# A change to a kernel

A Trainium2 kernel in raw Bass. Each change is traced through the code before it is run; then its result is given, and at the end why.

## The inputs

From the reference program:

~~~python
D_MODEL = 1024
BATCH = 1
SEQ = 2048
DEPTH = 1
CHUNK = 64
Q_BLOCK = 128
N_MEM = 256
EPS = 1e-6
ROPE_THETA = 500000.0
SB_HEADS = 8
SB_HEAD_DIM = D_MODEL // 16
SB_WIDTH = SB_HEADS * SB_HEAD_DIM
DF_HEADS = 4
DF_QK_DIM = D_MODEL // 32
DF_V_DIM = 2 * DF_QK_DIM
DF_WIDTH = DF_HEADS * DF_V_DIM
DF_ROT_DIMS = DF_QK_DIM // 4
MEM_HEADS = 4
MEM_HEAD_DIM = D_MODEL // 16
MEM_WIDTH = MEM_HEADS * MEM_HEAD_DIM
MIX_WIDTH = SB_WIDTH + DF_WIDTH + MEM_WIDTH
PROJ_SIZES = (SB_WIDTH, SB_WIDTH, SB_WIDTH, SB_WIDTH,
              2 * DF_HEADS * DF_QK_DIM, 2 * DF_HEADS * DF_QK_DIM,
              DF_WIDTH, DF_WIDTH,
              MEM_WIDTH, MEM_WIDTH)
PROJ_WIDTH = sum(PROJ_SIZES)
kernel_name = 'hymba_stickbreak_diffattn_memxattn_block'
_drawn_inputs = setup_inputs
def setup_inputs(seed: int = 0) -> dict:
    key = jax.random.key(seed)
    ks = jax.random.split(key, 12)
    f32 = jnp.float32
    x = jax.random.normal(ks[0], (BATCH, SEQ, D_MODEL), f32)
    mem = jax.random.normal(ks[1], (BATCH, N_MEM, D_MODEL), f32)
    offset = jax.random.randint(ks[2], (BATCH, 1), 0, 4096, dtype=jnp.int32)
    positions = (offset + jnp.arange(SEQ, dtype=jnp.int32)[None, :]).astype(jnp.int32)
    w_in = jax.random.normal(ks[3], (DEPTH, D_MODEL, PROJ_WIDTH), f32) * D_MODEL ** -0.5
    w_mem_kv = jax.random.normal(ks[4], (DEPTH, D_MODEL, 2 * MEM_WIDTH), f32) * D_MODEL ** -0.5
    w_out = jax.random.normal(ks[5], (DEPTH, MIX_WIDTH, D_MODEL), f32) * MIX_WIDTH ** -0.5
    g_pre = 1.0 + 0.02 * jax.random.normal(ks[6], (DEPTH, D_MODEL), f32)
    g_post = 1.0 + 0.02 * jax.random.normal(ks[7], (DEPTH, D_MODEL), f32)
    g_mem = 1.0 + 0.02 * jax.random.normal(ks[8], (DEPTH, D_MODEL), f32)
    g_subln = 1.0 + 0.02 * jax.random.normal(ks[9], (DEPTH, DF_V_DIM), f32)
    df_lambda = 0.1 * jax.random.normal(ks[10], (DEPTH, 4, DF_QK_DIM), f32)
    return {'x': x, 'mem': mem, 'positions': positions, 'w_in': w_in, 'w_mem_kv': w_mem_kv,
            'w_out': w_out, 'g_pre': g_pre, 'g_post': g_post, 'g_mem': g_mem,
            'g_subln': g_subln, 'df_lambda': df_lambda}
def setup_inputs(seed=0):
    import zlib
    import numpy as np
    out = dict(_drawn_inputs(seed))
    spreads = {}
    factors = {'g_post': 4.056, 'g_mem': 8.0, 'g_subln': 5.688, 'df_lambda': 4.744}
    for name, (base, spread) in spreads.items():
        noise = np.random.default_rng([zlib.crc32(name.encode()), seed]).standard_normal(out[name].shape)
        drawn = base * np.exp(spread * noise) if base else spread * noise
        out[name] = __import__('jax').numpy.asarray(drawn.astype(out[name].dtype))
    for name, factor in factors.items():
        out[name] = (out[name] * factor).astype(out[name].dtype)
    return out
~~~

## The kernel

This version passes the check below. Parts that the changes do not touch are left out, as marked.

~~~python
from contextlib import ExitStack
import math
import numpy as np
import concourse.bass as bass
from concourse import mybir
F32 = mybir.dt.float32
F32R = mybir.dt.float32r
BF16 = mybir.dt.bfloat16
I32 = mybir.dt.int32
ACT = mybir.ActivationFunctionType
ALU = mybir.AluOpType
AXX = mybir.AxisListType.X
P = 128
D = 1024
S = 2048
DC = D // P
SB = S // P
TQ = 512
NT = S // TQ
NMEM = 256
EPS = 1e-6
HD = 64
SB_H, DF_H, M_H = 8, 4, 4
DQ = 32
V_W = (SB_H + DF_H) * HD
WIDE, NARROW = 256, 128
N_V, N_G = V_W // WIDE, D // WIDE
C_SB = N_V + N_G
C_MK = C_SB + SB_H
C_M = C_MK + 4
C_DF = C_M + M_H // 2
NEG = -1e30
Z_MAX = 44.0
THETA = 500000.0
LAMBDA_INIT = 0.8 - 0.6 * math.exp(-0.3 * 0)
SB_STEPS = [(t, kb, max(0, kb - 4 * t)) for t in range(NT) for kb in range(4 * t + 4)]
N_ST = len(SB_STEPS)
SB_LAST = {t: max(i for i, s in enumerate(SB_STEPS) if s[0] == t) for t in range(NT)}
SB_MULS = [i for i, s in enumerate(SB_STEPS) if s[1] > 0]
DF_STEPS = [(t, kb, max(0, kb - 4 * t), m) for t in range(NT) for kb in range(4 * t + 4) for m in range(2)]
N_DF = len(DF_STEPS)
DF_UNITS = []
for _t in range(NT):
    DF_UNITS += [("max", _t, j, m, c, min(TQ, (4 * _t + j + 1) * P - c * TQ))
                 for j in range(4) for m in range(2) for c in range(_t + 1)]
    DF_UNITS += [("row", _t, 0, m, 0, 0) for m in range(2)]
N_UN = len(DF_UNITS)
def df_unit_range(t):
    idx = [u for u, x in enumerate(DF_UNITS) if x[1] == t]
    return idx[0], idx[-1] + 1
def df_order(final):
    out = [("u", u) for u in range(*df_unit_range(0))]
    step = 0
# ... lines 54 to 72 left out
DF_ORDER = {final: df_order(final) for final in (False, True)}
def build(nc, x, mem, positions, w_wide, w_narrow, w_out, g_pre, g_post, g_mem, g_subln,
          df_lambda, const_sq, const_col, out):
    ctx = ExitStack()
    with ctx:
        def sb(name, shape, dt, stack=ctx):
            return stack.enter_context(nc.sbuf_tensor(name, shape, dt))
        def sem(name):
            return ctx.enter_context(nc.semaphore(name))
        def dram(name, shape):
            return nc.dram_tensor(name, shape, F32, kind="Internal").ap()
# ... lines 84 to 88 left out
        negtri = sb("negtri", [P, P], F32R)
        rotperm = sb("rotperm", [P, P], F32)
        ident_b = sb("ident_b", [P, P], BF16)
        sb_mask = sb("sb_mask", [P, P], BF16)
# ... lines 93 to 100 left out
        ring = sb("ring", [P, 6, TQ], F32)
        v1 = sb("v1", [P, SB, HD + 1], F32)
        acc = sb("acc", [P, 2, 4, HD], F32)
        ps = ctx.enter_context(nc.psum_tensor("ps", [P, 8, 512], F32))
# ... lines 105 to 118 left out
                sb_s = sb("sb_s", [P, S], F32R, a)
                sb_ma = sb("sb_ma", [P, S], F32R, a)
                sb_mb = sb("sb_mb", [P, S], F32R, a)
# ... lines 122 to 150 left out
        def w_hi(cols, dc):
            return w_hl[:, dc * cols:(dc + 1) * cols]
        def w_lo(cols, dc):
            return w_hl[:, (DC + dc) * cols:(DC + dc + 1) * cols]
        def raw(cols, dc):
            return w_raw[:, dc * cols:(dc + 1) * cols]
# ... lines 157 to 160 left out
        def col(k, u, n=1):
            return small[:, 8 + 8 * k + 4 * u:8 + 8 * k + 4 * u + n]
# ... lines 163 to 169 left out
        pos_in, trig_ch, trig_val, trig_out = sem("pos_in"), sem("trig_ch"), sem("trig_val"), sem("trig_out")
        sp_ps, sp_act, sp_dve = sem("sp_ps"), sem("sp_act"), sem("sp_dve")
        sb_z, sb_e, sb_ln, sb_sp, sb_hi, sb_lo, sb_cum, sb_w, sb_o, sb_acc, sb_ch = (
            sem("sb_" + n) for n in ("z", "e", "ln", "sp", "hi", "lo", "cum", "w", "o", "acc", "ch"))
# ... lines 174 to 200 left out
        def _(sp):
# ... lines 202 to 208 left out
            def load_x(t, u):
                sp.dma_start(xb[:, u, :], x[bass.ts(t, P), :]).then_inc(x_in[u], 16)
# ... lines 211 to 230 left out
            def store_gates(c):
                for b in range(8):
                    sp.wait_ge(vg_ok, c * 8 + (N_V * 8 + 8 + b + 1))
                    for r in range(2):
                        s = (2 * b + r) * P
                        sp.dma_start(gate_scr[s:s + P, bass.ts(c, WIDE)],
                                     ring[:, b % 2, r * WIDE:(r + 1) * WIDE]).then_inc(vg_out[b % 2], 16)
# ... lines 238 to 274 left out
            def differential(h, final):
                for n in range(NT):
                    sp.wait_ge(df_t1, 1 + h * NT + n)
                    sp.wait_ge(df_t2, 1 + h * NT + n)
                    sp.dma_start(w_raw[:, DC * NARROW:].rearrange("p (q s) -> p q s", q=2)[:, 0, :],
                                 rot_scr[0, :, n * TQ:(n + 1) * TQ]).then_inc(df_cs, 16)
                    sp.dma_start(w_raw[:, DC * NARROW:].rearrange("p (q s) -> p q s", q=2)[:, 1, :],
                                 rot_scr[1, :, n * TQ:(n + 1) * TQ]).then_inc(df_cs, 16)
                    if n == 0:
                        sp.wait_ge(df_o, 1 + h * N_DF)
                        sp.dma_start(v1[:, :, 0:HD], v_rows[h + SB_H]).then_inc(df_v, 16)
                if not final:
                    sp.wait_ge(w_lo_ok, h * DC + (C_DF + 1) * DC)
                    sp.dma_start(w_raw_n, w_narrow[h + (C_DF + 1 - C_SB)]).then_inc(w_raw_in, 16)
                for t in range(NT):
                    sp.wait_ge(df_yok, h * NT + (t + 1))
# ... lines 291 to 298 left out
            def load_y(t, u):
                sp.dma_start(yb[:, u, :], y_scr[bass.ts(t, P), :]).then_inc(o_in[u], 16)
                sp.dma_start(gb[:, u, :], gate_scr[bass.ts(t, P), :]).then_inc(o_in[u], 16)
            def load_xr(t, u):
                sp.dma_start(xr[:, u, :], x[bass.ts(t, P), :]).then_inc(o_xr[u], 16)
            def store(t, u):
                sp.wait_ge(o_fin, t + 1)
                sp.dma_start(out[bass.ts(t, P), :], ob[:, u, :]).then_inc(o_out[u], 16)
# ... lines 307 to 321 left out
        def _(pe):
            pe.wait_ge(const_ok, 8)
            def transposes(t, u, free):
                pe.wait_ge(h_rows, t + 1)
                for dc in range(DC):
                    if dc % 4 == 0 and free is not None:
                        pe.wait_ge(ht_lo_ok, free + (dc // 4 + 1))
                    mm = pe.transpose(ps[:, 2 * u + dc // 4, (dc % 4) * P:(dc % 4 + 1) * P],
                                      hb[:, u, dc * P:(dc + 1) * P], ident[:])
                mm.then_inc(ht_ps, 1)
# ... lines 332 to 337 left out
            with pe.Fori(0, N_V + N_G) as c:
                for b in range(8):
# ... lines 340 to 351 left out
                    mm.then_inc(vg_ps, 1)
            def project(c, n, bank, done):
                for dc in range(DC):
                    if n == 0:
                        pe.wait_ge(w_lo_ok, c * DC + (dc + 1))
                    cols = slice(n * TQ, (n + 1) * TQ)
                    pe.matmul(ps[:, bank, :], w_hi(NARROW, dc), ht_hi[:, dc, cols], start=(dc == 0), stop=False)
                    pe.matmul(ps[:, bank, :], w_hi(NARROW, dc), ht_lo[:, dc, cols], start=False, stop=False)
                    mm = pe.matmul(ps[:, bank, :], w_lo(NARROW, dc), ht_hi[:, dc, cols], start=False, stop=(dc == DC - 1))
                    if n == NT - 1 and dc < DC - 1:
                        mm.then_inc(w_free, 1)
                mm.then_inc(done, 1)
            def sb_scores(h, i):
                t, kb, j0 = SB_STEPS[i]
                if kb == 0:
                    pe.wait_ge(sp_act, h * 12 + 3 * (t + 1))
                    pe.wait_ge(sp_dve, h * 8 + 2 * (t + 1))
                if i >= 4:
                    pe.wait_ge(sb_w, h * N_ST + (i - 3))
                z = ps[:, i % 4, j0 * P:TQ]
                cols = slice(t * TQ + j0 * P, (t + 1) * TQ)
                diag = kb >= 4 * t
                pe.matmul(z, sb_s[:, kb * P:(kb + 1) * P], sb_ma[:, cols], start=True, stop=False)
                mm = pe.matmul(z, sb_s[:, kb * P:(kb + 1) * P], sb_mb[:, cols], start=False, stop=True)
                if diag:
                    mm = pe.matmul(ps[:, i % 4, j0 * P:(j0 + 1) * P], ident_b[:], sb_mask[:], start=False, stop=True,
                                   skip_group_check=True)
                mm.then_inc(sb_z, 1)
            def sb_sums(h, i):
                j0 = SB_STEPS[i][2]
                pe.wait_ge(sb_lo, h * N_ST + (i + 1))
                for part in (sp_hi, sp_lo):
                    mm = pe.matmul(ps[:, i % 4, j0 * P:TQ], negtri[:], part[:, i % 2, j0 * P:TQ], start=False, stop=True,
                                   skip_group_check=True)
                mm.then_inc(sb_cum, 1)
            def sb_values(h, i):
                t, kb, j0 = SB_STEPS[i]
                if i == 0:
                    pe.wait_ge(sb_v, h * 16 + 16)
                pe.wait_ge(sb_acc, 1 + h * N_ST + max(0, i - 1))
                pe.wait_ge(sb_w, h * N_ST + (i + 1))
                for j in range(j0, 4):
                    mm = pe.matmul(ps[:, 4 + i % 2, j * (HD + 1):(j + 1) * (HD + 1)], ring[:, 3 + i % 2, j * P:(j + 1) * P],
                                   v1[:, kb, :], start=True, stop=True)
                mm.then_inc(sb_o, 1)
            pe.wait_ge(vg_ok, 8 * (N_V + N_G + 1))
            def stick(h, final):
                for n in (1, 2):
                    if n == 2:
                        pe.wait_ge(sp_act, h * 12 + 3)
                        pe.wait_ge(sp_dve, h * 8 + 2)
                    project(h + C_SB, n, 6 + n % 2, sp_ps)
                for i in range(N_ST + 4):
                    if i == 2:
                        pe.wait_ge(sp_act, h * 12 + 6)
                        pe.wait_ge(sp_dve, h * 8 + 4)
                        project(h + C_SB, 3, 7, sp_ps)
                    if i == N_ST and not final:
                        project(h + (C_SB + 1), 0, 6, sp_ps)
                    if i < N_ST:
                        sb_scores(h, i)
                    if 3 <= i < N_ST + 3:
                        sb_sums(h, i - 3)
                    if i >= 4:
                        sb_values(h, i - 4)
            project(C_SB, 0, 6, sp_ps)
            pe.wait_ge(sb_zero, 1)
            with pe.Fori(0, SB_H - 1) as h:
                stick(h, False)
            stick(SB_H - 1, True)
            for b in range(2):
                pe.wait_ge(mm_h, b + 1)
                for dc in range(DC):
                    if dc % 4 == 0 and b == 1:
                        pe.wait_ge(mm_lo, dc // 4 + 1)
# ... lines 427 to 522 left out
            def df_values(h, i):
                t, kb, j0, m = DF_STEPS[i]
                if i == 0:
                    pe.wait_ge(df_v, h * 16 + 16)
                if kb == 0 and m == 0:
                    pe.wait_ge(df_fin, 1 + h * NT + max(0, t - 1))
                pe.wait_ge(df_e, h * N_DF + (i + 1))
                for j in range(j0, 4):
                    mm = pe.matmul(ps[:, 4 + 2 * (t % 2) + m, j * (HD + 1):(j + 1) * (HD + 1)], ring[:, i % 3, j * P:(j + 1) * P],
                                   v1[:, kb, :], start=(kb == 0 and j == 0), stop=(kb == 4 * t + j), skip_group_check=True)
                mm.then_inc(df_o, 1)
# ... lines 534 to 560 left out
            def out_transposes(t, u, free):
                pe.wait_ge(o_yg, t + 1)
                for dc in range(DC):
                    if dc % 4 == 0 and free is not None:
                        pe.wait_ge(o_tlo, free + (dc // 4 + 1))
                    mm = pe.transpose(ps[:, 2 * u + dc // 4, (dc % 4) * P:(dc % 4 + 1) * P],
                                      yb[:, u, dc * P:(dc + 1) * P], ident[:])
                mm.then_inc(o_tps, 1)
            def out_products(t, u, free):
                pe.wait_ge(o_tlo, t * 2 + 2)
                for g in range(2):
                    if free is not None:
                        pe.wait_ge(o_n, free + (g + 1))
                    dst, cols = ps[:, 4 + 2 * u + g, :], slice(g * 512, (g + 1) * 512)
                    for dc in range(DC):
                        pe.matmul(dst, yt_hi[:, u, dc, :], wo_hi[:, dc, cols], start=(dc == 0), stop=False)
                        pe.matmul(dst, yt_hi[:, u, dc, :], wo_lo[:, dc, cols], start=False, stop=False)
                        mm = pe.matmul(dst, yt_lo[:, u, dc, :], wo_hi[:, dc, cols], start=False, stop=(dc == DC - 1))
                    mm.then_inc(o_ps, 1)
# ... lines 580 to 594 left out
        def _(act):
            act.preload_act_table_set("natural_log_exp_and_others")
            def split_hi(c, cols, dc, free, whole=False):
                if dc == 0:
                    act.wait_ge(w_raw_in, c * 16 + 16)
                if free is not None:
                    done, value = free
                    if dc < DC - 1 and not whole:
                        act.wait_ge(w_free, c * (DC - 1) + (dc + 1 - (DC - 1)))
                    else:
                        act.wait_ge(done, value)
                nc.scalar.activation(w_hi(cols, dc), raw(cols, dc), ACT.Copy).then_inc(w_hi_ok, 1)
            def rsqrt_of(var, ln, y0, var_ok, n, ln_ok, y0_ok):
                act.wait_ge(var_ok, n)
                nc.scalar.activation(ln, var, ACT.Ln).then_inc(ln_ok, 1)
                act.wait_ge(ln_ok, n)
                nc.scalar.activation(y0, ln, ACT.Exp, scale=-0.5).then_inc(y0_ok, 1)
            def norm_square(t, u):
                act.wait_ge(x_in[u], (t - u) * 8 + 16)
                act.wait_ge(ht_ps, 1 + t - 1) if not isinstance(t, int) or t >= 2 else None
                nc.scalar.activation(hb[:, u, :], xb[:, u, :], ACT.Square, accum_out=col(0, u)).then_inc(x_sq, 1)
            def norm_hi(t, u):
                act.wait_ge(ht_ps, 1 + t + 1)
                for g in range(2):
                    nc.scalar.activation(ht_hi[:, 4 * g:4 * g + 4, bass.ts(t, P)],
                                         ps[:, 2 * u + g, :].rearrange("p (c s) -> p c s", c=4), ACT.Copy).then_inc(ht_hi_ok, 1)
            act.wait_ge(lam_ch, 2)
            nc.scalar.activation(small[:, 2:4], small[:, 4:6], ACT.Exp).then_inc(lam_e, 1)
            norm_square(0, 0)
            rsqrt_of(col(1, 0), col(2, 0), col(3, 0), x_var, 1, x_ln, x_y0)
# ... lines 625 to 645 left out
            def vg_last(c):
                return (vg_ps, c * 8)
            with act.Fori(0, N_V) as c:
                for b in range(8):
# ... lines 650 to 653 left out
                    act.wait_ge(vg_ps, c * 8 + (b + 1))
                    nc.scalar.activation(ring[:, b % 2, :], ps[:, b, :], ACT.Copy).then_inc(vg_ok, 1)
            def gates(c, cols):
                for b in range(8):
                    if b == 7:
                        for dc in range(DC):
                            split_hi(c + (N_V + 1), cols, dc, (vg_ps, c * 8 + (N_V * 8 + 8)), whole=cols == NARROW)
                    act.wait_ge(vg_ok, c * 8 + (N_V * 8 + 8 + b - 1))
                    act.wait_ge(vg_ps, c * 8 + (N_V * 8 + b + 1))
                    nc.scalar.activation(ring[:, 2 + b % 2, :], ps[:, b, :], ACT.Exp, scale=-1.0).then_inc(vg_e, 1)
            with act.Fori(0, N_G - 1) as c:
                gates(c, WIDE)
            gates(N_G - 1, NARROW)
            def sb_exp_z(h, i):
                j0 = SB_STEPS[i][2]
                if i >= 3:
                    act.wait_ge(sb_lo, h * N_ST + (i - 2))
                act.wait_ge(sb_z, h * N_ST + (i + 1))
                nc.scalar.activation(ring[:, i % 3, j0 * P:], ps[:, i % 4, j0 * P:], ACT.Exp).then_inc(sb_e, 1)
            def sb_log(h, i):
                j0 = SB_STEPS[i][2]
                act.wait_ge(sb_e, h * N_ST + (i + 1))
                nc.scalar.activation(ring[:, i % 3, j0 * P:], ring[:, i % 3, j0 * P:], ACT.Ln, bias=1.0).then_inc(sb_ln, 1)
            def sb_exp_w(h, i):
                j0 = SB_STEPS[i][2]
                if i >= 2:
                    act.wait_ge(sb_o, 1 + h * N_ST + (i - 1))
                act.wait_ge(sb_cum, h * N_ST + (i + 1))
                nc.scalar.activation(ring[:, 3 + i % 2, j0 * P:], ps[:, i % 4, j0 * P:], ACT.Exp).then_inc(sb_w, 1)
            act.wait_ge(trig_out, 32)
            for q in range(2):
                act.wait_ge(vg_out[q], 1 + 32 * 4 * (N_V + N_G))
            def sb_stack_hi(h, n):
                cols = slice(n * TQ, (n + 1) * TQ)
                act.wait_ge(sp_ps, h * NT + (n + 1))
                nc.scalar.activation(sb_ma[0:HD, cols], ps[0:HD, 6 + n % 2, :], ACT.Copy, scale=HD ** -0.5).then_inc(sp_act, 1)
                nc.scalar.activation(sb_s[HD:P, cols], ps[HD:P, 6 + n % 2, :], ACT.Copy).then_inc(sp_act, 1)
                nc.scalar.activation(sb_ma[HD:P, cols], ps[0:HD, 6 + n % 2, :], ACT.Copy, scale=HD ** -0.5).then_inc(sp_act, 1)
            def stick(h, final):
                for n in (1, 2):
                    sb_stack_hi(h, n)
                for i in range(N_ST + 3):
                    if i == 2:
                        sb_stack_hi(h, 3)
                    if i < N_ST:
                        sb_exp_z(h, i)
                    if 1 <= i <= N_ST:
                        sb_log(h, i - 1)
                    if i == N_ST and not final:
                        sb_stack_hi(h + 1, 0)
                    if i >= 3:
                        sb_exp_w(h, i - 3)
                    if 4 <= i < 4 + DC:
                        split_hi(h + (C_SB + 1), NARROW, i - 4, (sp_ps, h * NT + NT))
            sb_stack_hi(0, 0)
            with act.Fori(0, SB_H - 1) as h:
                stick(h, False)
            stick(SB_H - 1, True)
            for b in range(2):
                act.wait_ge(mm_in, 32 + 16 * b)
                if b:
                    act.wait_ge(mm_ps, 1)
                nc.scalar.activation(mem_h, mem_x, ACT.Square, accum_out=col(0, b)).then_inc(mm_sq, 1)
                rsqrt_of(col(1, b), col(2, b), col(3, b), mm_ch, 5 * b + 1, mm_ln, mm_y0) if b == 0 else None
                if b:
                    act.wait_ge(mm_ch, 6)
                    nc.scalar.activation(col(2, 1), col(1, 1), ACT.Ln).then_inc(mm_ln, 1)
                    act.wait_ge(mm_ln, 2)
                    nc.scalar.activation(col(3, 1), col(2, 1), ACT.Exp, scale=-0.5).then_inc(mm_y0, 1)
                act.wait_ge(mm_ps, b + 1)
                for g in range(2):
                    nc.scalar.activation(mt_hi[:, 4 * g:4 * g + 4, b * P:(b + 1) * P],
                                         ps[:, g, :].rearrange("p (c s) -> p c s", c=4), ACT.Copy).then_inc(mm_hi, 1)
            for k in range(4):
                for dc in range(DC):
                    split_hi(C_MK + k + 1, NARROW, dc, (mm_kv, k + 1))
                act.wait_ge(mm_kv, k + 1)
                if k < 2:
                    nc.scalar.activation(km_hi[:, k, :], ps[:, 2 + k, 0:NMEM], ACT.Copy).then_inc(mm_ka, 1)
                else:
                    nc.scalar.activation(vm[:, :, (k - 2) * P:(k - 1) * P], ps[:, 2 * k:2 * k + 2, 0:P], ACT.Copy).then_inc(mm_ka, 1)
            for p in range(2):
                for n in range(NT):
                    act.wait_ge(m_pj, p * NT + n + 1)
                    nc.scalar.activation(qm_hi[:, n * TQ:(n + 1) * TQ], ps[:, 6 + n % 2, :], ACT.Copy, scale=HD ** -0.5).then_inc(m_qhi, 1)
                for i in range(SB + 1):
                    if i < SB:
# ... lines 741 to 747 left out
                    if i >= 1:
                        k = i - 1
                        act.wait_ge(m_t, p * SB + k + 1)
                        act.wait_ge(m_o, max(0, p * SB + k - 1))
                        nc.scalar.activation(ring[:, 2 + k % 2, :], ps[:, 4 + k % 2, :], ACT.Copy).then_inc(m_pt, 1)
                    if 4 <= i < 4 + DC:
                        split_hi(C_M + p + 1, NARROW, i - 4, (m_pj, (p + 1) * NT))
            def df_place_hi(h, n):
                cols = slice(n * TQ, (n + 1) * TQ)
                if n >= 2:
                    act.wait_ge(df_pl_d, h * 16 + 4 * (n - 1))
                    act.wait_ge(df_lo, h * NT + (n - 1))
                act.wait_ge(df_x2, h * NT + (n + 1))
                nc.scalar.activation(hi_tmp[:, n % 2, :], ring[:, 4 + n % 2, :], ACT.Copy).then_inc(df_hi, 1)
                act.wait_ge(df_hi, h * NT + (n + 1))
                for m in range(2):
                    for r in (0, 2 * DQ):
                        k0 = 2 * DQ + m * DQ
                        nc.scalar.activation(df_s[m][r:r + DQ, cols], hi_tmp[k0:k0 + DQ, n % 2, :].bitcast(F32), ACT.Copy).then_inc(df_pl_a, 1)
            def df_exp(h, i):
                j0 = DF_STEPS[i][2]
                act.wait_ge(df_o, 1 + h * N_DF + max(0, i - 2))
                act.wait_ge(df_z, h * N_DF + (i + 1))
                nc.scalar.activation(ring[:, i % 3, j0 * P:], ps[:, i % 2, j0 * P:], ACT.Exp, scale=DQ ** -0.5).then_inc(df_e, 1)
            def differential(h, final):
                for n in range(NT + 1):
                    if n < NT:
# ... lines 775 to 777 left out
                        act.wait_ge(df_pj, h * NT + (n + 1))
                        nc.scalar.activation(ring[:, n % 2, :], ps[:, 2 + n % 2, :], ACT.Copy).then_inc(df_x, 1)
                    if n >= 1:
                        df_place_hi(h, n - 1)
                for what, k in DF_ORDER[final]:
# ... lines 783 to 788 left out
                    if what == "w":
                        act.wait_ge(wo_in[k % 2], 16 * (k // 2 + 1))
                        nc.scalar.activation(wo_hi[:, k, :], w_raw[:, (k % 2) * D:(k % 2 + 1) * D], ACT.Copy).then_inc(wo_hi_ok, 1)
            with act.Fori(0, DF_H - 1) as h:
                differential(h, False)
            differential(DF_H - 1, True)
            def out_hi(t, u, free):
                act.wait_ge(o_tps, t + 1)
                if free is not None:
                    act.wait_ge(o_ps, free)
                for g in range(2):
                    nc.scalar.activation(yt_hi[:, u, 4 * g:4 * g + 4, :],
                                         ps[:, 2 * u + g, :].rearrange("p (c s) -> p c s", c=4), ACT.Copy).then_inc(o_thi, 1)
            def out_square(t, u, free):
                if free is not None:
                    act.wait_ge(o_out[u], free)
                    act.wait_ge(o_fin, t - 1)
                for g in range(2):
                    act.wait_ge(o_ps, t * 2 + (g + 1))
                    nc.scalar.activation(ob[:, u, g * 512:(g + 1) * 512], ps[:, 4 + 2 * u + g, :], ACT.Square,
                                         accum_out=col(g, u)).then_inc(o_sq, 1)
                rsqrt_of(col(2, u), col(3, u), col(4, u), o_var, t + 1, o_ln, o_y0)
# ... lines 811 to 823 left out
        def _(dve):
            def split_lo(c, cols, dc):
                dve.wait_ge(w_hi_ok, c * DC + (dc + 1))
                nc.vector.tensor_tensor(w_lo(cols, dc), raw(cols, dc), w_hi(cols, dc).bitcast(F32), ALU.subtract).then_inc(w_lo_ok, 1)
            def newton(var, y0, tmp, y, chain, n):
                nc.vector.tensor_tensor(tmp, y0, y0, ALU.mult).then_inc(chain, 1)
                dve.wait_ge(chain, n + 1)
                nc.vector.tensor_tensor(tmp, tmp, var, ALU.mult).then_inc(chain, 1)
                dve.wait_ge(chain, n + 2)
                nc.vector.tensor_scalar(tmp, tmp, -0.5, 1.5, ALU.mult, ALU.add).then_inc(chain, 1)
                dve.wait_ge(chain, n + 3)
                nc.vector.tensor_tensor(y, tmp, y0, ALU.mult).then_inc(chain, 1)
                dve.wait_ge(chain, n + 4)
# ... lines 837 to 847 left out
            def norm_var(t, u):
                dve.wait_ge(x_sq, t + 1)
                nc.vector.tensor_scalar(col(1, u), col(0, u), 1.0 / D, EPS, ALU.mult, ALU.add).then_inc(x_var, 1)
            def norm_rows(t, u):
                dve.wait_ge(x_y0, t + 1)
                newton(col(1, u), col(3, u), col(4, u), col(5, u), x_nr, t * 4)
                nc.vector.scalar_tensor_tensor(out=hb[:, u, :], in0=xb[:, u, :], scalar=col(5, u), in1=gpre_b[:],
                                               op0=ALU.mult, op1=ALU.mult).then_inc(h_rows, 1)
            def norm_lo(t, u):
                for g in range(2):
                    dve.wait_ge(ht_hi_ok, t * 2 + (g + 1))
                    rows = (slice(None), slice(4 * g, 4 * g + 4), bass.ts(t, P))
                    nc.vector.tensor_tensor(ht_lo[rows], ps[:, 2 * u + g, :].rearrange("p (c s) -> p c s", c=4),
                                            ht_hi[rows].bitcast(F32), ALU.subtract).then_inc(ht_lo_ok, 1)
            norm_var(0, 0)
            norm_rows(0, 0)
            dve.wait_ge(lam_e, 1)
            nc.vector.tensor_tensor(small[:, 6:7], small[:, 2:3], small[:, 3:4], ALU.subtract).then_inc(sb_ch, 1)
            dve.wait_ge(sb_ch, 3)
            nc.vector.tensor_scalar(lam, small[:, 6:7], LAMBDA_INIT, None, ALU.add).then_inc(sb_ch, 1)
# ... lines 868 to 888 left out
            dve.wait_ge(trig_ch, 2)
            nc.vector.tensor_scalar(turns[:], turns[:], magic, None, ALU.subtract).then_inc(trig_ch, 1)
            dve.wait_ge(trig_ch, 3)
            for k, (part, base) in enumerate(((c1, ang), (c2, red), (c3, red))):
# ... lines 893 to 916 left out
                    dve.wait_ge(vg_ch, c * 16 + (2 * b + 2))
                    nc.vector.tensor_tensor(ring[:, b % 2, :], ps[:, b, :], e, ALU.mult).then_inc(vg_ok, 1)
            with dve.Fori(0, N_G - 1) as c:
                gates(c, WIDE)
            gates(N_G - 1, NARROW)
            def sb_softplus(h, i):
                j0 = SB_STEPS[i][2]
                dve.wait_ge(sb_ln, h * N_ST + (i + 1))
                sp_ = ring[:, i % 3, j0 * P:]
                nc.vector.scalar_tensor_tensor(out=sp_, in0=sp_, scalar=Z_MAX, in1=ps[:, i % 4, j0 * P:],
                                               op0=ALU.min, op1=ALU.max).then_inc(sb_sp, 1)
                if i >= 2:
                    dve.wait_ge(sb_cum, h * N_ST + (i - 1))
                dve.wait_ge(sb_sp, h * N_ST + (i + 1))
                nc.vector.tensor_copy(sp_hi[:, i % 2, j0 * P:], sp_).then_inc(sb_hi, 1)
            def sb_add(h, i):
                t, kb, j0 = SB_STEPS[i]
                o = ps[:, 4 + i % 2, 0:4 * (HD + 1)].rearrange("p (j d) -> p j d", j=4)[:, j0:, :]
                a = acc[:, t % 2, j0:, :]
                dve.wait_ge(sb_o, 1 + h * N_ST + (i + 1))
                if kb == 0:
                    dve.wait_ge(sb_yout[t % 2], 1 + h * 32 + (16 if t >= 2 else 0))
                    nc.vector.tensor_copy(a, o[:, :, 0:HD]).then_inc(sb_acc, 1)
                    return
                dve.wait_ge(sb_acc, 1 + h * N_ST + i)
                nc.vector.scalar_tensor_tensor(out=a, in0=o[:, :, HD:HD + 1].broadcast_to((P, 4 - j0, HD)), scalar=-1.0, in1=a,
                                               op0=ALU.add, op1=ALU.mult).then_inc(sb_ch, 1)
                dve.wait_ge(sb_ch, h * len(SB_MULS) + (5 + SB_MULS.index(i)))
                nc.vector.tensor_tensor(a, o[:, :, 0:HD], a, ALU.subtract).then_inc(sb_acc, 1)
            def sb_stack_lo(h, n):
                cols = slice(n * TQ, (n + 1) * TQ)
                dve.wait_ge(sp_act, h * 12 + (3 * n + 3))
                nc.vector.scalar_tensor_tensor(out=sb_mb[HD:P, cols], in0=ps[0:HD, 6 + n % 2, :], scalar=HD ** -0.5,
                                               in1=sb_ma[0:HD, cols].bitcast(F32), op0=ALU.mult, op1=ALU.subtract).then_inc(sp_dve, 1)
                nc.vector.tensor_tensor(sb_s[0:HD, cols], ps[HD:P, 6 + n % 2, :], sb_s[HD:P, cols].bitcast(F32),
                                        ALU.subtract).then_inc(sp_dve, 1)
            def stick(h, final):
                for n in (1, 2):
                    sb_stack_lo(h, n)
                for i in range(N_ST + 5):
                    if i == 2:
                        sb_stack_lo(h, 3)
                    if i >= 5:
                        sb_add(h, i - 5)
                    if 1 <= i <= N_ST:
                        sb_softplus(h, i - 1)
                    if i == N_ST and not final:
                        sb_stack_lo(h + 1, 0)
                    if 5 <= i < 5 + DC:
                        split_lo(h + (C_SB + 1), NARROW, i - 5)
            dve.wait_ge(trig_out, 32)
            nc.vector.memset(sb_mb[0:HD, :].bitcast(F32), 0.0).then_inc(sb_zero, 1)
            sb_stack_lo(0, 0)
            with dve.Fori(0, SB_H - 1) as h:
                stick(h, False)
            stick(SB_H - 1, True)
            for b in range(2):
                dve.wait_ge(mm_sq, b + 1)
                nc.vector.tensor_scalar(col(1, b), col(0, b), 1.0 / D, EPS, ALU.mult, ALU.add).then_inc(mm_ch, 1)
                dve.wait_ge(mm_y0, b + 1)
                newton(col(1, b), col(3, b), col(4, b), col(5, b), mm_ch, 5 * b + 1)
                nc.vector.scalar_tensor_tensor(out=mem_h, in0=mem_x, scalar=col(5, b), in1=mem_g,
                                               op0=ALU.mult, op1=ALU.mult).then_inc(mm_h, 1)
                for g in range(2):
                    dve.wait_ge(mm_hi, 2 * b + g + 1)
                    rows = (slice(None), slice(4 * g, 4 * g + 4), slice(b * P, (b + 1) * P))
                    nc.vector.tensor_tensor(mt_lo[rows], ps[:, g, :].rearrange("p (c s) -> p c s", c=4),
                                            mt_hi[rows].bitcast(F32), ALU.subtract).then_inc(mm_lo, 1)
            for k in range(4):
                for dc in range(DC):
                    split_lo(C_MK + k + 1, NARROW, dc)
                if k < 2:
                    dve.wait_ge(mm_ka, k + 1)
                    nc.vector.tensor_tensor(km_lo[:, k, :], ps[:, 2 + k, 0:NMEM], km_hi[:, k, :].bitcast(F32), ALU.subtract).then_inc(mm_kd, 1)
            for p in range(2):
                for n in range(NT):
                    cols = slice(n * TQ, (n + 1) * TQ)
                    dve.wait_ge(m_qhi, p * NT + n + 1)
                    nc.vector.scalar_tensor_tensor(out=qm_lo[:, cols], in0=ps[:, 6 + n % 2, :], scalar=HD ** -0.5,
                                                   in1=qm_hi[:, cols].bitcast(F32), op0=ALU.mult, op1=ALU.subtract).then_inc(m_qlo, 1)
                for i in range(SB + 2):
                    if i < SB:
# ... lines 999 to 1018 left out
            def df_rotate(h, n):
# ... lines 1020 to 1029 left out
                if n >= 2:
                    dve.wait_ge(df_pl_p, 1 + h * 16 + 4 * (n - 1))
                nc.vector.tensor_tensor(lo_tmp[:, n % 2, :], x2, hi_tmp[:, n % 2, :].bitcast(F32), ALU.subtract).then_inc(df_lo, 1)
                for m in range(2):
                    for r in (0, DQ):
                        nc.vector.tensor_copy(df_m[m][r:r + DQ, cols], hi_tmp[m * DQ:(m + 1) * DQ, n % 2, :].bitcast(F32)).then_inc(df_pl_d, 1)
            def df_unit(h, u):
                kind, t, j, m, c, w = DF_UNITS[u]
                dve.wait_ge(df_ups, h * N_UN + (u + 1))
                if kind == "row":
                    nc.vector.tensor_copy(df_m[m][96:97, t * TQ:(t + 1) * TQ], ps[96:97, 2 + u % 2, :]).then_inc(df_mx, 1)
                    return
                nc.vector.tensor_reduce(pmax[:, m, j, c:c + 1], ps[:, 2 + u % 2, 0:w], AXX, ALU.max).then_inc(df_mx, 1)
                if DF_UNITS[u + 1][0] == "row":
                    dve.wait_ge(df_mx, 1 + h * N_UN + (u + 1))
                    nc.vector.tensor_reduce(mx8, pmax.rearrange("p m j c -> p (m j) c")[:, :, 0:t + 1], AXX, ALU.max).then_inc(df_cb, 1)
                    dve.wait_ge(df_cb, h * NT + (t + 1))
                    nc.vector.tensor_scalar(nm_win[:, 96:104], mx8, -1.0, None, ALU.mult).then_inc(df_nm, 1)
            def df_end(h, t):
                o = [ps[:, 4 + 2 * (t % 2) + m, 0:4 * (HD + 1)].rearrange("p (j d) -> p j d", j=4) for m in range(2)]
                a, ch = acc[:, t % 2], h * 24 + 6 * t
                dve.wait_ge(df_o, 1 + h * N_DF + (max(i for i, s in enumerate(DF_STEPS) if s[0] == t) + 1))
                dve.wait_ge(df_yout[t % 2], 1 + h * 32 + (16 if t >= 2 else 0))
                for m in range(2):
                    nc.vector.reciprocal(rc[:, m, :], o[m][:, :, HD]).then_inc(df_fch, 1)
# ... lines 1055 to 1067 left out
            def df_norm(h, t):
                a = acc[:, t % 2]
                dve.wait_ge(df_y0, h * NT + (t + 1))
                newton(col(4, 0, 4), col(6, 0, 4), col(5, 1, 4), col(6, 1, 4), df_gch, h * 24 + (6 * t + 1))
                nc.vector.tensor_tensor(a, a, col(6, 1, 4).unsqueeze(2).broadcast_to((P, 4, HD)), ALU.mult).then_inc(df_gch, 1)
                dve.wait_ge(df_gch, h * 24 + (6 * t + 6))
                nc.vector.tensor_tensor(a, a, gsub_b.unsqueeze(1).broadcast_to((P, 4, HD)), ALU.mult).then_inc(df_yok, 1)
# ... lines 1075 to 1112 left out
            def out_gate(t, u, value):
                dve.wait_ge(o_in[u], value)
                nc.vector.tensor_tensor(yb[:, u, :], yb[:, u, :], gb[:, u, :], ALU.mult).then_inc(o_yg, 1)
            def out_lo(t, u):
                for g in range(2):
                    dve.wait_ge(o_thi, t * 2 + (g + 1))
                    nc.vector.tensor_tensor(yt_lo[:, u, 4 * g:4 * g + 4, :], ps[:, 2 * u + g, :].rearrange("p (c s) -> p c s", c=4),
                                            yt_hi[:, u, 4 * g:4 * g + 4, :].bitcast(F32), ALU.subtract).then_inc(o_tlo, 1)
# ... lines 1121 to 1161 left out
            def differential(h):
                for n in range(NT):
                    cols = slice(n * TQ, (n + 1) * TQ)
                    pool.wait_ge(df_lo, h * NT + (n + 1))
                    for m in range(2):
                        for k, (dst, q0, src) in enumerate(((df_s, DQ, 2 * DQ + m * DQ), (df_m, 2 * DQ, m * DQ))):
                            pool.wait_ge(df_pl_p, 1 + h * 16 + (4 * n + 2 * m + k))
                            pool.sem_inc(pool_go, 1)
                            nc.gpsimd.tensor_scalar(dst[m][q0:q0 + DQ, cols], lo_tmp[src:src + DQ, n % 2, :].bitcast(F32),
                                                    1.0, 0.0, ALU.mult, ALU.add).then_inc(df_pl_p, 1)
# ... lines 1172 to 1179 left out
def kernel(x, mem, positions, w_in, w_mem_kv, w_out, g_pre, g_post, g_mem, g_subln, df_lambda):
    import concourse.bacc as bacc
    from concourse.bass_utils import run_bass_kernel_spmd
    def tiled(cols):
        return np.ascontiguousarray(cols.reshape(DC, P, -1).transpose(1, 0, 2).reshape(P, -1))
# ... lines 1185 to 1187 left out
    part, at = {}, 0
    for name, n in zip(names, sizes):
        part[name] = w[:, at:at + n]
# ... lines 1191 to 1194 left out
    def head(q, k, h):
        return np.concatenate([part[q][:, h * HD:(h + 1) * HD], part[k][:, h * HD:(h + 1) * HD]], axis=1)
# ... lines 1197 to 1225 left out
    args = [nc.dram_tensor(n, a.shape, mybir.dt.from_np(a.dtype), kind="ExternalInput").ap() for n, a in arrays.items()]
    args.append(nc.dram_tensor("out_y", (S, D), F32, kind="ExternalOutput").ap())
# ... lines 1228 to 1231 left out
~~~

## The check

Each version is built for the chip and then run in the instruction-level simulator with its race detector on. The run must end, and the outputs must be finite and agree with the reference within bounds. A version can fail by a data race, a semaphore race, a deadlock, NaN or inf, wrong values, a read of memory that it has not written, or a refusal by the build. The simulator fills memory that was never written with NaN and refuses most reads of bytes that still belong to an earlier tile.

## Change 1, to the kernel above

~~~diff
--- before.py
+++ after.py
@@ -36,6 +36,10 @@
 SB_STEPS = [(t, kb, max(0, kb - 4 * t)) for t in range(NT) for kb in range(4 * t + 4)]
 N_ST = len(SB_STEPS)
 SB_LAST = {t: max(i for i, s in enumerate(SB_STEPS) if s[0] == t) for t in range(NT)}
+Z_BANK = (0, 1, 2, 3, 6)
+PJ_BANK = (7, 6, 7, 7)
+SB_PROJECT = ((1, 3), (2, 5), (3, 14))
+SB_SPLIT = SB_PROJECT[-1][1] + 4
 SB_MULS = [i for i, s in enumerate(SB_STEPS) if s[1] > 0]
 DF_STEPS = [(t, kb, max(0, kb - 4 * t), m) for t in range(NT) for kb in range(4 * t + 4) for m in range(2)]
 N_DF = len(DF_STEPS)
@@ -366,22 +370,22 @@
                 if kb == 0:
                     pe.wait_ge(sp_act, h * 12 + 3 * (t + 1))
                     pe.wait_ge(sp_dve, h * 8 + 2 * (t + 1))
-                if i >= 4:
-                    pe.wait_ge(sb_w, h * N_ST + (i - 3))
-                z = ps[:, i % 4, j0 * P:TQ]
+                if i >= 5:
+                    pe.wait_ge(sb_w, h * N_ST + (i - 4))
+                z = ps[:, Z_BANK[i % 5], j0 * P:TQ]
                 cols = slice(t * TQ + j0 * P, (t + 1) * TQ)
                 diag = kb >= 4 * t
                 pe.matmul(z, sb_s[:, kb * P:(kb + 1) * P], sb_ma[:, cols], start=True, stop=False)
                 mm = pe.matmul(z, sb_s[:, kb * P:(kb + 1) * P], sb_mb[:, cols], start=False, stop=True)
                 if diag:
-                    mm = pe.matmul(ps[:, i % 4, j0 * P:(j0 + 1) * P], ident_b[:], sb_mask[:], start=False, stop=True,
+                    mm = pe.matmul(ps[:, Z_BANK[i % 5], j0 * P:(j0 + 1) * P], ident_b[:], sb_mask[:], start=False, stop=True,
                                    skip_group_check=True)
                 mm.then_inc(sb_z, 1)
             def sb_sums(h, i):
                 j0 = SB_STEPS[i][2]
                 pe.wait_ge(sb_lo, h * N_ST + (i + 1))
                 for part in (sp_hi, sp_lo):
-                    mm = pe.matmul(ps[:, i % 4, j0 * P:TQ], negtri[:], part[:, i % 2, j0 * P:TQ], start=False, stop=True,
+                    mm = pe.matmul(ps[:, Z_BANK[i % 5], j0 * P:TQ], negtri[:], part[:, i % 2, j0 * P:TQ], start=False, stop=True,
                                    skip_group_check=True)
                 mm.then_inc(sb_cum, 1)
             def sb_values(h, i):
@@ -396,25 +400,22 @@
                 mm.then_inc(sb_o, 1)
             pe.wait_ge(vg_ok, 8 * (N_V + N_G + 1))
             def stick(h, final):
-                for n in (1, 2):
-                    if n == 2:
-                        pe.wait_ge(sp_act, h * 12 + 3)
-                        pe.wait_ge(sp_dve, h * 8 + 2)
-                    project(h + C_SB, n, 6 + n % 2, sp_ps)
                 for i in range(N_ST + 4):
-                    if i == 2:
-                        pe.wait_ge(sp_act, h * 12 + 6)
-                        pe.wait_ge(sp_dve, h * 8 + 4)
-                        project(h + C_SB, 3, 7, sp_ps)
+                    for n, at in SB_PROJECT:
+                        if i == at:
+                            if n >= 2:
+                                pe.wait_ge(sp_act, h * 12 + 3 * (1 if n == 2 else 3))
+                                pe.wait_ge(sp_dve, h * 8 + 2 * (1 if n == 2 else 3))
+                            project(h + C_SB, n, PJ_BANK[n], sp_ps)
                     if i == N_ST and not final:
-                        project(h + (C_SB + 1), 0, 6, sp_ps)
+                        project(h + (C_SB + 1), 0, PJ_BANK[0], sp_ps)
                     if i < N_ST:
                         sb_scores(h, i)
                     if 3 <= i < N_ST + 3:
                         sb_sums(h, i - 3)
                     if i >= 4:
                         sb_values(h, i - 4)
-            project(C_SB, 0, 6, sp_ps)
+            project(C_SB, 0, PJ_BANK[0], sp_ps)
             pe.wait_ge(sb_zero, 1)
             with pe.Fori(0, SB_H - 1) as h:
                 stick(h, False)
@@ -669,7 +670,7 @@
                 if i >= 3:
                     act.wait_ge(sb_lo, h * N_ST + (i - 2))
                 act.wait_ge(sb_z, h * N_ST + (i + 1))
-                nc.scalar.activation(ring[:, i % 3, j0 * P:], ps[:, i % 4, j0 * P:], ACT.Exp).then_inc(sb_e, 1)
+                nc.scalar.activation(ring[:, i % 3, j0 * P:], ps[:, Z_BANK[i % 5], j0 * P:], ACT.Exp).then_inc(sb_e, 1)
             def sb_log(h, i):
                 j0 = SB_STEPS[i][2]
                 act.wait_ge(sb_e, h * N_ST + (i + 1))
@@ -679,33 +680,40 @@
                 if i >= 2:
                     act.wait_ge(sb_o, 1 + h * N_ST + (i - 1))
                 act.wait_ge(sb_cum, h * N_ST + (i + 1))
-                nc.scalar.activation(ring[:, 3 + i % 2, j0 * P:], ps[:, i % 4, j0 * P:], ACT.Exp).then_inc(sb_w, 1)
+                nc.scalar.activation(ring[:, 3 + i % 2, j0 * P:], ps[:, Z_BANK[i % 5], j0 * P:], ACT.Exp).then_inc(sb_w, 1)
             act.wait_ge(trig_out, 32)
             for q in range(2):
                 act.wait_ge(vg_out[q], 1 + 32 * 4 * (N_V + N_G))
-            def sb_stack_hi(h, n):
-                cols = slice(n * TQ, (n + 1) * TQ)
+            def sb_stack_hi(h, n, k):
+                cols, bank = slice(n * TQ, (n + 1) * TQ), PJ_BANK[n]
                 act.wait_ge(sp_ps, h * NT + (n + 1))
-                nc.scalar.activation(sb_ma[0:HD, cols], ps[0:HD, 6 + n % 2, :], ACT.Copy, scale=HD ** -0.5).then_inc(sp_act, 1)
-                nc.scalar.activation(sb_s[HD:P, cols], ps[HD:P, 6 + n % 2, :], ACT.Copy).then_inc(sp_act, 1)
-                nc.scalar.activation(sb_ma[HD:P, cols], ps[0:HD, 6 + n % 2, :], ACT.Copy, scale=HD ** -0.5).then_inc(sp_act, 1)
+                if k == 0:
+                    nc.scalar.activation(sb_ma[0:HD, cols], ps[0:HD, bank, :], ACT.Copy, scale=HD ** -0.5).then_inc(sp_act, 1)
+                if k == 1:
+                    nc.scalar.activation(sb_s[HD:P, cols], ps[HD:P, bank, :], ACT.Copy).then_inc(sp_act, 1)
+                if k == 2:
+                    nc.scalar.activation(sb_ma[HD:P, cols], ps[0:HD, bank, :], ACT.Copy, scale=HD ** -0.5).then_inc(sp_act, 1)
             def stick(h, final):
-                for n in (1, 2):
-                    sb_stack_hi(h, n)
                 for i in range(N_ST + 3):
-                    if i == 2:
-                        sb_stack_hi(h, 3)
+                    if i == SB_PROJECT[0][1]:
+                        for k in range(3):
+                            sb_stack_hi(h, 1, k)
+                    if 1 <= i <= N_ST:
+                        sb_log(h, i - 1)
                     if i < N_ST:
                         sb_exp_z(h, i)
-                    if 1 <= i <= N_ST:
-                        sb_log(h, i - 1)
-                    if i == N_ST and not final:
-                        sb_stack_hi(h + 1, 0)
                     if i >= 3:
                         sb_exp_w(h, i - 3)
-                    if 4 <= i < 4 + DC:
-                        split_hi(h + (C_SB + 1), NARROW, i - 4, (sp_ps, h * NT + NT))
-            sb_stack_hi(0, 0)
+                    for n, at in SB_PROJECT[1:]:
+                        if at <= i < at + 3:
+                            sb_stack_hi(h, n, i - at)
+                    if i == N_ST and not final:
+                        for k in range(3):
+                            sb_stack_hi(h + 1, 0, k)
+                    if SB_SPLIT <= i < SB_SPLIT + DC:
+                        split_hi(h + (C_SB + 1), NARROW, i - SB_SPLIT, (sp_ps, h * NT + NT))
+            for k in range(3):
+                sb_stack_hi(0, 0, k)
             with act.Fori(0, SB_H - 1) as h:
                 stick(h, False)
             stick(SB_H - 1, True)
@@ -923,7 +931,7 @@
                 j0 = SB_STEPS[i][2]
                 dve.wait_ge(sb_ln, h * N_ST + (i + 1))
                 sp_ = ring[:, i % 3, j0 * P:]
-                nc.vector.scalar_tensor_tensor(out=sp_, in0=sp_, scalar=Z_MAX, in1=ps[:, i % 4, j0 * P:],
+                nc.vector.scalar_tensor_tensor(out=sp_, in0=sp_, scalar=Z_MAX, in1=ps[:, Z_BANK[i % 5], j0 * P:],
                                                op0=ALU.min, op1=ALU.max).then_inc(sb_sp, 1)
                 if i >= 2:
                     dve.wait_ge(sb_cum, h * N_ST + (i - 1))
@@ -943,30 +951,35 @@
                                                op0=ALU.add, op1=ALU.mult).then_inc(sb_ch, 1)
                 dve.wait_ge(sb_ch, h * len(SB_MULS) + (5 + SB_MULS.index(i)))
                 nc.vector.tensor_tensor(a, o[:, :, 0:HD], a, ALU.subtract).then_inc(sb_acc, 1)
-            def sb_stack_lo(h, n):
-                cols = slice(n * TQ, (n + 1) * TQ)
+            def sb_stack_lo(h, n, k):
+                cols, bank = slice(n * TQ, (n + 1) * TQ), PJ_BANK[n]
                 dve.wait_ge(sp_act, h * 12 + (3 * n + 3))
-                nc.vector.scalar_tensor_tensor(out=sb_mb[HD:P, cols], in0=ps[0:HD, 6 + n % 2, :], scalar=HD ** -0.5,
-                                               in1=sb_ma[0:HD, cols].bitcast(F32), op0=ALU.mult, op1=ALU.subtract).then_inc(sp_dve, 1)
-                nc.vector.tensor_tensor(sb_s[0:HD, cols], ps[HD:P, 6 + n % 2, :], sb_s[HD:P, cols].bitcast(F32),
-                                        ALU.subtract).then_inc(sp_dve, 1)
+                if k == 0:
+                    nc.vector.scalar_tensor_tensor(out=sb_mb[HD:P, cols], in0=ps[0:HD, bank, :], scalar=HD ** -0.5,
+                                                   in1=sb_ma[0:HD, cols].bitcast(F32), op0=ALU.mult, op1=ALU.subtract).then_inc(sp_dve, 1)
+                if k == 1:
+                    nc.vector.tensor_tensor(sb_s[0:HD, cols], ps[HD:P, bank, :], sb_s[HD:P, cols].bitcast(F32),
+                                            ALU.subtract).then_inc(sp_dve, 1)
             def stick(h, final):
-                for n in (1, 2):
-                    sb_stack_lo(h, n)
                 for i in range(N_ST + 5):
-                    if i == 2:
-                        sb_stack_lo(h, 3)
+                    if i == SB_PROJECT[0][1] + 1:
+                        for k in range(2):
+                            sb_stack_lo(h, 1, k)
                     if i >= 5:
                         sb_add(h, i - 5)
                     if 1 <= i <= N_ST:
                         sb_softplus(h, i - 1)
+                    for n, at in SB_PROJECT[1:]:
+                        if at + 3 <= i < at + 5:
+                            sb_stack_lo(h, n, i - at - 3)
                     if i == N_ST and not final:
-                        sb_stack_lo(h + 1, 0)
-                    if 5 <= i < 5 + DC:
-                        split_lo(h + (C_SB + 1), NARROW, i - 5)
-            dve.wait_ge(trig_out, 32)
+                        for k in range(2):
+                            sb_stack_lo(h + 1, 0, k)
+                    if SB_SPLIT < i <= SB_SPLIT + DC:
+                        split_lo(h + (C_SB + 1), NARROW, i - SB_SPLIT - 1)
             nc.vector.memset(sb_mb[0:HD, :].bitcast(F32), 0.0).then_inc(sb_zero, 1)
-            sb_stack_lo(0, 0)
+            for k in range(2):
+                sb_stack_lo(0, 0, k)
             with dve.Fori(0, SB_H - 1) as h:
                 stick(h, False)
             stick(SB_H - 1, True)
~~~

### Trace

1. The diff, hunk by hunk.
- Constants: `Z_BANK = (0,1,2,3,6)`, `PJ_BANK = (7,6,7,7)`, `SB_PROJECT = ((1,3),(2,5),(3,14))`, `SB_SPLIT`. The name `SB_PROJECT[-1][1]` is 14, so `SB_SPLIT` is 18. The pairs are (n, at), so `SB_PROJECT[0][1]` is 3.
- PE `sb_scores`, `sb_sums`: z bank becomes `Z_BANK[i % 5]`, and the wait becomes `sb_w >= h*40 + i-4` from i = 5.
- PE `stick`: projections 1, 2, 3 move to i = 3, 5, 14, in banks 6, 7, 7. Projection 0 uses bank 7.
- ACT: z reads use the new banks, `sb_stack_hi` is split by k, log now precedes exp_z, and the weight split moves to i = 18..25.
- DVE: z read bank, `sb_stack_lo` split by k, weight split at i = 19..26, and `dve.wait_ge(trig_out, 32)` is removed before the memset of `sb_mb[0:HD]`.

2. Z bank rotation. N_ST = 4+8+12+16 = 40. At i = 5 the bank is 0, last held by step 0, and the wait is `sb_w >= h*40+1`, so exp_w(0) is complete. At i = 24 the bank is 6, last held by step 19, and the wait is h*40+20. At i = 39 the bank is 6, step 34 before it, and the wait is h*40+35. The softplus read of each old step precedes its `sb_lo`, `sb_cum` and `sb_w`. The distance of five matches the wait.

3. Does projection 1 in bank 6 meet z? At i = 3 it writes bank 6. Steps 0..3 use banks 0..3. Step 4 writes bank 6, and it has kb = 0, t = 1, so PE waits `sp_act >= h*12+6` and `sp_dve >= h*8+4`, both readers of projection 1 complete. On the next head the former user is z(39), whose exp_w is required by `pe.wait_ge(sb_w, h * N_ST + (i + 1))` in `sb_values(h, 39)` at PE trip 43. Closed both ways.

4. Bank 7. Projection 2 at i = 5 waits sp_act h*12+3 and sp_dve h*8+2: projection 0 has been read. Projection 3 at i = 14 waits h*12+9 and h*8+6: projection 2 has been read. Projection 0 of the next head at i = 40 follows scores 24 (t = 3, kb = 0), which waited h*12+12 and h*8+8. The first projection 0 follows `pe.wait_ge(vg_ok, 8 * (N_V + N_G + 1))`, so gate reads of bank 7 are over.

5. Does any placement starve another engine? Projection 1: PE trip 3 issues it before scores(3) and sums(0). ACT trip 3 waits sp_ps h*4+2 first, having done exp_z 0..2 and log 0..1. PE trip 3 reaches the projection with no wait on ACT in trips 1 and 2. DVE takes `sb_stack_lo(h,1,k)` at trip 4, before softplus(3), after softplus(2), which needs `sb_cum >= h*40+1`, from sums(0) at PE trip 3, and `sb_ln` of step 2, from ACT trip 3. PE trip 4 needs sp_dve h*8+4, which DVE gives at the start of trip 4. No cycle.

6. Projection 2: ACT trips 5, 6, 7 and DVE trips 8, 9. DVE trip 9 first does `sb_add(4)`, needing values(4) from PE trip 8, and softplus(8), needing sums(6) at PE trip 9. PE first needs sp_dve h*8+6 at scores(12). Projection 3: ACT 14..16, DVE 17 and 18, needed at scores(24). Both have room.

7. ACT reorder: trip i does log(i-1), then exp_z(i). `sb_e` of step i-1 came in the previous trip. exp_z(i) overwrites ring slot i%3 under `sb_lo >= h*40+i-2`, so step i-3 is finished. The count order of each semaphore stays monotone, since sp_act rises by three per n in order 1, 2, 3, 0.

8. Operand tiles. `sb_ma`, `sb_s`, `sb_mb` columns of n are written while scores of t < n read only keys kb < 4t+4 and queries of t. Head h+1 column 0 is written after its sp_ps, behind scores(39) on PE; the Trainium skill's TensorE page states that matmuls complete in program order. No overlap is open.

9. Weight split at 18..25. Its `w_free` threshold for c = h+C_SB+1 is (c-1)*7+dc+1, given by projection 3 at PE trip 14; dc = 7 waits sp_ps h*4+4. DVE finishes at 26, and projection 0 of the next head needs it at PE trip 40. Could SP block? `sb_add(12)` at DVE trip 17 waits `sb_yout[0] >= 1+h*32+16`, the store for t = 0. If SP held that store behind this later split, DVE would stop at 17. The SP order for stick is left out. The printed SP `differential` waits only for the current head's split before its stores, which is no cycle if stick is alike. This cannot be settled.

10. PSUM flags. Scores start with start=True on bank 6, clearing bits, and nothing else writes bank 6 until sums of that step. The diagonal mask and the sums accumulate as before. The values remain the same arithmetic.

11. The removed wait. Which access did it guard? The stack writes of DVE wait on `sp_act`, and ACT still has `act.wait_ge(trig_out, 32)` before its first stack write, so those inherit it. The memset `nc.vector.memset(sb_mb[0:HD, :].bitcast(F32), 0.0)` waits on nothing now. `trig_out` has 32 = two DMA completions, the trig tables leaving SBUF. `sb_mb` is allocated in the inner stack `a`, so its bytes are evidently shared with a former scope; the exact addresses are left out.

12. Does another chain order it? Before the memset DVE has run the gates, whose printed waits concern `vg_ch`. Gate-store completions on `vg_out` are other semaphores. The Trainium skill's DMA page says that DMAs on one queue or engine are not ordered by completion, and only the full semaphore count shows the data moved. A later gate store completing is not counted here as showing the trig DMA done. A wait of SP on `trig_out` followed by something DVE waits on would close it, yet none is printed. ACT's wait comes after its own last gate work and feeds DVE only through sp_act, after the memset.

13. Weighing. The bank rotation, the projection moves and the reorder close by quoted waits. Two places stay open: the SP order of step 9, speculative, and the memset of step 11, where the only printed DVE guard against trig DMA reads of the reused bytes is gone. The second is met first, before head 0. The forecast is a data race between the `sb_mb` memset and the outgoing trig DMA, subject to the unseen layout.

Verdict before the run: it fails with a data race (chance of passing: 27 in 100).

### Result

The version passed the check.

## Why change 1 passed

A near version deadlocked:

~~~text
DeadlockException: Deadlock detected!
simulate(): machine quiescent with 12 timeline(s) still parked — deadlock:
  Core 0: PE waits for DVE, DVE waits for PE.
  The program has branches, so an instruction said to be still to come may never run.
  Core 0: PE is stuck at I-1301 (Matmult, kernel.py:378): sp_dve (Sem129) is 2 and must be >= 4. DVE I-9241 (TensorScalarPtr, kernel.py:956) would add 1, but comes 3 instructions after I-9234, where DVE is stuck; 13 more instructions would add to it.
[cut]
~~~

From that version to this one:

~~~diff
--- before.py
+++ after.py
@@ -696,4 +696,7 @@
             def stick(h, final):
                 for i in range(N_ST + 3):
+                    if i == SB_PROJECT[0][1]:
+                        for k in range(3):
+                            sb_stack_hi(h, 1, k)
                     if 1 <= i <= N_ST:
                         sb_log(h, i - 1)
@@ -702,8 +705,7 @@
                     if i >= 3:
                         sb_exp_w(h, i - 3)
-                    for n, at in SB_PROJECT:
-                        for k in range(3):
-                            if i == at + (0 if n == 1 else k):
-                                sb_stack_hi(h, n, k)
+                    for n, at in SB_PROJECT[1:]:
+                        if at <= i < at + 3:
+                            sb_stack_hi(h, n, i - at)
                     if i == N_ST and not final:
                         for k in range(3):
@@ -961,12 +963,14 @@
             def stick(h, final):
                 for i in range(N_ST + 5):
+                    if i == SB_PROJECT[0][1] + 1:
+                        for k in range(2):
+                            sb_stack_lo(h, 1, k)
                     if i >= 5:
                         sb_add(h, i - 5)
                     if 1 <= i <= N_ST:
                         sb_softplus(h, i - 1)
-                    for n, at in SB_PROJECT:
-                        for k in range(2):
-                            if i == at + (1 if n == 1 else 3 + k):
-                                sb_stack_lo(h, n, k)
+                    for n, at in SB_PROJECT[1:]:
+                        if at + 3 <= i < at + 5:
+                            sb_stack_lo(h, n, i - at - 3)
                     if i == N_ST and not final:
                         for k in range(2):
~~~

The easiest place to break is the low half of projection 1. `sb_scores(h, 4)` has `kb == 0` and t = 1, so PE waits for `sp_dve >= h*8+4`. `sb_sums(h, 1)` comes after it in the same PE trip, 4. On DVE, `sb_softplus(h, 3)` waits for `sb_cum >= h*40+2`, which `sb_sums(h, 1)` supplies. Both `sb_stack_lo(h, 1, k)` calls must therefore precede `sb_softplus(h, 3)`. In this version they do: `if i == SB_PROJECT[0][1] + 1:` stands at the head of DVE trip 4. By then DVE has needed only `sb_cum >= h*40+1`, from PE trip 3.

The near version ran the same calls in trip 4 after `sb_softplus`. Its message fits head 0: PE is stuck with `sp_dve` at 2, needing 4, and the DVE instruction I-9241 that would add 1 comes after I-9234, where DVE is stuck. I-9234 is likely held by the `sb_cum` wait of `sb_softplus(0, 3)`; the message does not print that semaphore. The ACT placement was not the cycle: its old place, after `sb_exp_w(h, 0)`, needed only PE trip 3.

The rule comes from the code: each queue issues in order, so a producer must not follow a wait that needs its own consumer.

The trace in hindsight. Step 11 went wrong, and steps 12 and 13 built on it. It said that the bytes of `sb_mb` "is allocated in the inner stack `a`, so its bytes are evidently shared with a former scope", and step 13 turned that into a race with an outgoing trig DMA. Being entered on stack `a` shows a scope, not an overlap with the source of that DMA. No printed line pairs the two, so a removed wait with no shown conflicting access should have stayed a small doubt. The pass shows that the checker found no unordered overlap there; it settles nothing about the chip (not run), and the printed lines do not tell whether the bytes differ or another wait orders them.

Step 9's possible stall through `sb_yout` did not occur in the passing version. Step 5 was correct and visited the decisive place, "before softplus(3)", but did not state that softplus(3) needs `sb_sums(h, 1)`, which stands behind `sb_scores(h, 4)`. The other counts hold on recount.

To carry over. When production is moved into a software-pipelined loop, compare its place inside the trip with the neighbouring waits: it must precede any wait whose supplier is queued behind its consumer. A removed wait supports a forecast of a race over reused SBUF bytes only if the printed code shows two accesses to the same bytes.
